# Tail stage: the last quarter's second half of the residual loads and adds moves to the weight staging buffers and the vector engine, with the scalar engine's weight splits and empties reordered

A Trainium2 kernel in raw Bass, reviewed for correctness before it was run.

## The reference

~~~python
import functools
import jax, jax.numpy as jnp
from jax import lax
import numpy as np
D_MODEL = 1024
BATCH = 1
SEQ = 1024
DEPTH = 2
DEC_BATCH = 8
DEC_SEQ = 8
PAST_LEN = 8192
PAGE_SIZE = 128
N_AB_LAYERS = (DEPTH + 1) // 2
N_CD_LAYERS = DEPTH // 2
D_A = D_MODEL // 2
CONV_A = 3
N_HEADS_B = 8
NOPE_DIM = 64
ROPE_DIM = 32
V_DIM = 64
Q_RANK = 384
KV_RANK = 256
ROPE_THETA = 10000.0
Q_BLOCK = 128
D_C = D_MODEL // 2
CONV_C = 31
D_D = D_MODEL // 2
G_D = 8
CHUNK = 128
D_FF = ((8 * D_MODEL // 3 + 255) // 256) * 256
D_IN_AB = 3 * D_A + Q_RANK + KV_RANK + ROPE_DIM
D_MIX_AB = D_A + N_HEADS_B * V_DIM
D_IN_CD = 2 * D_C + 2 * D_D
D_MIX_CD = D_C + D_D
EPS = 1e-6
NEG_INF = -1e30
SCALE_B = (NOPE_DIM + ROPE_DIM) ** -0.5
kernel_name = 'hybrid_shortconv_mla_conformer_gmlp_step'
def rmsnorm(x, g):
    xf = x.astype(jnp.float32)
    y = xf * lax.rsqrt(jnp.mean(xf * xf, axis=-1, keepdims=True) + EPS)
    return (y * g.astype(jnp.float32)).astype(x.dtype)
def layernorm(x, g, b):
    xf = x.astype(jnp.float32)
    xc = xf - jnp.mean(xf, axis=-1, keepdims=True)
    y = xc * lax.rsqrt(jnp.mean(xc * xc, axis=-1, keepdims=True) + EPS)
    return (y * g.astype(jnp.float32) + b.astype(jnp.float32)).astype(x.dtype)
def causal_dwconv(x_hist, w):
    return lax.conv_general_dilated(
        x_hist, w[:, None, :].astype(x_hist.dtype), window_strides=(1,), padding='VALID',
        dimension_numbers=('NWC', 'WIO', 'NWC'), feature_group_count=x_hist.shape[-1])
def rope_tables(pos, dtype):
    inv_freq = ROPE_THETA ** (-jnp.arange(0, ROPE_DIM, 2, dtype=jnp.float32) / ROPE_DIM)
    ang = pos.astype(jnp.float32)[:, None] * inv_freq[None, :]
    return jnp.cos(ang).astype(dtype), jnp.sin(ang).astype(dtype)
def apply_rope(x, cos, sin):
    x1, x2 = jnp.split(x, 2, axis=-1)
    return jnp.concatenate([x1 * cos - x2 * sin, x2 * cos + x1 * sin], axis=-1)
def modulation(c, w_mod, b_mod):
    m = jax.nn.silu(c) @ w_mod + b_mod
    return [q[:, None, :] for q in jnp.split(m, 6, axis=-1)]
def swiglu(h, wg, wu, wd):
    return (jax.nn.silu(h @ wg) * (h @ wu)) @ wd
def mla_scores(q_lat, q_pe, ckv, kpe):
    s = jnp.einsum('bhsr,btr->bhst', q_lat, ckv) + jnp.einsum('bhsk,btk->bhst', q_pe, kpe)
    return s.astype(jnp.float32) * SCALE_B
def prompt_attend(q_lat, q_pe, ckv, kpe):
    b, h, s, r = q_lat.shape
    nb = s // Q_BLOCK
    ql = q_lat.reshape(b, h, nb, Q_BLOCK, r).transpose(2, 0, 1, 3, 4)
    qp = q_pe.reshape(b, h, nb, Q_BLOCK, ROPE_DIM).transpose(2, 0, 1, 3, 4)
    key_pos = jnp.arange(s)
    def block(args):
        qlb, qpb, blk = args
        q_pos = blk * Q_BLOCK + jnp.arange(Q_BLOCK)
        sc = jnp.where(key_pos[None, :] <= q_pos[:, None], mla_scores(qlb, qpb, ckv, kpe), NEG_INF)
        p = jax.nn.softmax(sc, axis=-1).astype(ckv.dtype)
        return jnp.einsum('bhst,btr->bhsr', p, ckv)
    o = lax.map(block, (ql, qp, jnp.arange(nb)))
    return o.transpose(1, 2, 0, 3, 4).reshape(b, h, s, r)
def online_update(carry, sc, v):
    m, l, acc = carry
    m_new = jnp.maximum(m, jnp.max(sc, axis=-1))
    alpha = jnp.exp(m - m_new)
    p = jnp.exp(sc - m_new[..., None])
    l_new = l * alpha + jnp.sum(p, axis=-1)
    acc_new = acc * alpha[..., None] + jnp.einsum('bhst,btr->bhsr', p, v.astype(jnp.float32))
    return (m_new, l_new, acc_new)
def paged_attend(q_lat, q_pe, ckv_new, kpe_new, cache_ckv, cache_kpe, page_table, layer):
    b, h, s, r = q_lat.shape
    init = (jnp.full((b, h, s), NEG_INF, jnp.float32),
            jnp.zeros((b, h, s), jnp.float32),
            jnp.zeros((b, h, s, r), jnp.float32))
    def page_step(carry, pages):
        ck = cache_ckv[layer, pages]
        kp = cache_kpe[layer, pages]
        return online_update(carry, mla_scores(q_lat, q_pe, ck, kp), ck), None
    carry, _ = lax.scan(page_step, init, page_table.T)
    causal = jnp.tril(jnp.ones((s, s), dtype=bool))
    sc = jnp.where(causal, mla_scores(q_lat, q_pe, ckv_new, kpe_new), NEG_INF)
    _, l, acc = online_update(carry, sc, ckv_new)
    return (acc / l[..., None]).astype(q_lat.dtype)
def ab_mixer(h, pos, conv_hist, attend, w_in, conv_w, q_norm, w_q_up, kv_norm, w_kv_up, w_out):
    b, s, _ = h.shape
    proj = h @ w_in
    gate_out, gate_in, xa, cq, ckv, kpe = jnp.split(
        proj, [D_A, 2 * D_A, 3 * D_A, 3 * D_A + Q_RANK, 3 * D_A + Q_RANK + KV_RANK], axis=-1)
    z_hist = jnp.concatenate([conv_hist, gate_in * xa], axis=1)
    ya = gate_out * causal_dwconv(z_hist, conv_w)
    new_conv = z_hist[:, -(CONV_A - 1):]
    cos, sin = rope_tables(pos, h.dtype)
    q = (rmsnorm(cq, q_norm) @ w_q_up).reshape(b, s, N_HEADS_B, NOPE_DIM + ROPE_DIM)
    q_nope = q[..., :NOPE_DIM]
    q_pe = apply_rope(q[..., NOPE_DIM:], cos[:, None, :], sin[:, None, :]).transpose(0, 2, 1, 3)
    ckv = rmsnorm(ckv, kv_norm)
    kpe = apply_rope(kpe, cos, sin)
    w_kv = w_kv_up.reshape(KV_RANK, N_HEADS_B, NOPE_DIM + V_DIM)
    w_uk, w_uv = w_kv[..., :NOPE_DIM], w_kv[..., NOPE_DIM:]
    q_lat = jnp.einsum('bshn,rhn->bhsr', q_nope, w_uk)
    o_lat = attend(q_lat, q_pe, ckv, kpe)
    yb = jnp.einsum('bhsr,rhv->bshv', o_lat, w_uv).reshape(b, s, N_HEADS_B * V_DIM)
    y = jnp.concatenate([ya, yb], axis=-1) @ w_out
    return y, new_conv, ckv, kpe
def chunk_spatial(u, v, w_sp, b_sp, n):
    b, s, _ = v.shape
    wm = jnp.tril(w_sp[:, :n, :n])
    vg = v.reshape(b, s // n, n, G_D, D_D // G_D)
    sv = jnp.einsum('gts,bcsgd->bctgd', wm, vg) + b_sp[:, :n].T[None, None, :, :, None]
    return u * sv.reshape(b, s, D_D)
def cd_mixer(h, conv_hist, chunk_rows, w_in, conv_w, conv_b, ln_c_g, ln_c_b, ln_v_g, ln_v_b,
             w_sp, b_sp, w_out):
    proj = h @ w_in
    a, g, u, v = jnp.split(proj, [D_C, 2 * D_C, 2 * D_C + D_D], axis=-1)
    hist = jnp.concatenate([conv_hist, a * jax.nn.sigmoid(g)], axis=1)
    yc = causal_dwconv(hist, conv_w) + conv_b
    yc = jax.nn.silu(layernorm(yc, ln_c_g, ln_c_b))
    new_conv = hist[:, -(CONV_C - 1):]
    v = layernorm(v, ln_v_g, ln_v_b)
    yd = chunk_spatial(u, v, w_sp, b_sp, chunk_rows)
    y = jnp.concatenate([yc, yd], axis=-1) @ w_out
    return y, new_conv, v
def trunk(x, c, pos, hist_a, hist_c, attend, chunk_rows, p):
    conv_a, ckvs, kpes, conv_c, vds = [], [], [], [], []
    for l in range(DEPTH):
        sh_m, sc_m, g_m, sh_f, sc_f, g_f = modulation(c, p['w_mod'][l], p['b_mod'][l])
        h = rmsnorm(x, p['norm_mix_pre'][l]) * (1 + sc_m) + sh_m
        i = l // 2
        if l % 2 == 0:
            y, na, ckv, kpe = ab_mixer(
                h, pos, hist_a[i], functools.partial(attend, i), p['w_in_ab'][i], p['conv_a_w'][i],
                p['q_norm'][i], p['w_q_up'][i], p['kv_norm'][i], p['w_kv_up'][i], p['w_out_ab'][i])
            conv_a.append(na)
            ckvs.append(ckv)
            kpes.append(kpe)
        else:
            y, nc, vd = cd_mixer(
                h, hist_c[i], chunk_rows, p['w_in_cd'][i], p['conv_c_w'][i], p['conv_c_b'][i],
                p['ln_c_g'][i], p['ln_c_b'][i], p['ln_v_g'][i], p['ln_v_b'][i],
                p['w_spatial'][i], p['b_spatial'][i], p['w_out_cd'][i])
            conv_c.append(nc)
            vds.append(vd)
        x = x + g_m * rmsnorm(y, p['norm_mix_post'][l])
        h = rmsnorm(x, p['norm_ffn_pre'][l]) * (1 + sc_f) + sh_f
        f = swiglu(h, p['w_ffn_gate'][l], p['w_ffn_up'][l], p['w_ffn_down'][l])
        x = x + g_f * rmsnorm(f, p['norm_ffn_post'][l])
    return x, jnp.stack(conv_a), jnp.stack(ckvs), jnp.stack(kpes), jnp.stack(conv_c), jnp.stack(vds)
def setup_inputs(seed: int = 0) -> dict:
    key = jax.random.key(seed)
    def nrm(i, shape, scale):
        return jax.random.normal(jax.random.fold_in(key, i), shape, jnp.float32) * scale
    n_pages = PAST_LEN // PAGE_SIZE
    n_phys = (DEC_BATCH * n_pages * 5) // 4
    perm = jax.random.permutation(jax.random.fold_in(key, 1000), n_phys)
    page_table = perm[: DEC_BATCH * n_pages].reshape(DEC_BATCH, n_pages).astype(jnp.int32)
    na, nc, d = N_AB_LAYERS, N_CD_LAYERS, D_MODEL
    return {
        'x_prompt': nrm(0, (BATCH, SEQ, d), 1.0),
        'x_sample': nrm(1, (DEC_BATCH, DEC_SEQ, d), 1.0),
        'cache_ckv': nrm(2, (na, n_phys, PAGE_SIZE, KV_RANK), 1.0),
        'cache_kpe': nrm(3, (na, n_phys, PAGE_SIZE, ROPE_DIM), 1.0),
        'state_conv_a': nrm(4, (na, DEC_BATCH, CONV_A - 1, D_A), 1.0),
        'state_conv_c': nrm(5, (nc, DEC_BATCH, CONV_C - 1, D_C), 0.5),
        'page_table': page_table,
        'c_prompt': nrm(6, (BATCH, d), 1.0),
        'c_sample': nrm(7, (DEC_BATCH, d), 1.0),
        'w_mod': nrm(8, (DEPTH, d, 6 * d), d ** -0.5),
        'b_mod': nrm(9, (DEPTH, 6 * d), 0.01),
        'norm_mix_pre': 1.0 + nrm(10, (DEPTH, d), 0.05),
        'norm_mix_post': 1.0 + nrm(11, (DEPTH, d), 0.05),
        'norm_ffn_pre': 1.0 + nrm(12, (DEPTH, d), 0.05),
        'norm_ffn_post': 1.0 + nrm(13, (DEPTH, d), 0.05),
        'w_in_ab': nrm(14, (na, d, D_IN_AB), d ** -0.5),
        'conv_a_w': nrm(15, (na, CONV_A, D_A), CONV_A ** -0.5),
        'q_norm': 1.0 + nrm(16, (na, Q_RANK), 0.05),
        'w_q_up': nrm(17, (na, Q_RANK, N_HEADS_B * (NOPE_DIM + ROPE_DIM)), Q_RANK ** -0.5),
        'kv_norm': 1.0 + nrm(18, (na, KV_RANK), 0.05),
        'w_kv_up': nrm(19, (na, KV_RANK, N_HEADS_B * (NOPE_DIM + V_DIM)), KV_RANK ** -0.5),
        'w_out_ab': nrm(20, (na, D_MIX_AB, d), D_MIX_AB ** -0.5),
        'w_in_cd': nrm(21, (nc, d, D_IN_CD), d ** -0.5),
        'conv_c_w': nrm(22, (nc, CONV_C, D_C), CONV_C ** -0.5),
        'conv_c_b': nrm(23, (nc, D_C), 0.01),
        'ln_c_g': 1.0 + nrm(24, (nc, D_C), 0.05),
        'ln_c_b': nrm(25, (nc, D_C), 0.01),
        'ln_v_g': 1.0 + nrm(26, (nc, D_D), 0.05),
        'ln_v_b': nrm(27, (nc, D_D), 0.01),
        'w_spatial': nrm(28, (nc, G_D, CHUNK, CHUNK), CHUNK ** -0.5),
        'b_spatial': 1.0 + nrm(29, (nc, G_D, CHUNK), 0.1),
        'w_out_cd': nrm(30, (nc, D_MIX_CD, d), D_MIX_CD ** -0.5),
        'w_ffn_gate': nrm(31, (DEPTH, d, D_FF), d ** -0.5),
        'w_ffn_up': nrm(32, (DEPTH, d, D_FF), d ** -0.5),
        'w_ffn_down': nrm(33, (DEPTH, D_FF, d), D_FF ** -0.5),
    }
def reference(x_prompt, x_sample, cache_ckv, cache_kpe, state_conv_a, state_conv_c, page_table,
              c_prompt, c_sample, w_mod, b_mod, norm_mix_pre, norm_mix_post, norm_ffn_pre,
              norm_ffn_post, w_in_ab, conv_a_w, q_norm, w_q_up, kv_norm, w_kv_up, w_out_ab,
              w_in_cd, conv_c_w, conv_c_b, ln_c_g, ln_c_b, ln_v_g, ln_v_b, w_spatial, b_spatial,
              w_out_cd, w_ffn_gate, w_ffn_up, w_ffn_down):
    p = {
        'w_mod': w_mod, 'b_mod': b_mod, 'norm_mix_pre': norm_mix_pre,
        'norm_mix_post': norm_mix_post, 'norm_ffn_pre': norm_ffn_pre,
        'norm_ffn_post': norm_ffn_post, 'w_in_ab': w_in_ab, 'conv_a_w': conv_a_w,
        'q_norm': q_norm, 'w_q_up': w_q_up, 'kv_norm': kv_norm, 'w_kv_up': w_kv_up,
        'w_out_ab': w_out_ab, 'w_in_cd': w_in_cd, 'conv_c_w': conv_c_w, 'conv_c_b': conv_c_b,
        'ln_c_g': ln_c_g, 'ln_c_b': ln_c_b, 'ln_v_g': ln_v_g, 'ln_v_b': ln_v_b,
        'w_spatial': w_spatial, 'b_spatial': b_spatial, 'w_out_cd': w_out_cd,
        'w_ffn_gate': w_ffn_gate, 'w_ffn_up': w_ffn_up, 'w_ffn_down': w_ffn_down,
    }
    b_p, s_p, _ = x_prompt.shape
    zeros_a = jnp.zeros((N_AB_LAYERS, b_p, CONV_A - 1, D_A), x_prompt.dtype)
    zeros_c = jnp.zeros((N_CD_LAYERS, b_p, CONV_C - 1, D_C), x_prompt.dtype)
    y_prompt, sa_p, ckv_p, kpe_p, sc_p, _ = trunk(
        x_prompt, c_prompt, jnp.arange(s_p), zeros_a, zeros_c,
        lambda i, ql, qp, ck, kp: prompt_attend(ql, qp, ck, kp), CHUNK, p)
    past_len = page_table.shape[1] * PAGE_SIZE
    s_s = x_sample.shape[1]
    y_sample, sa_s, ckv_s, kpe_s, sc_s, vd_s = trunk(
        x_sample, c_sample, past_len + jnp.arange(s_s), state_conv_a, state_conv_c,
        lambda i, ql, qp, ck, kp: paged_attend(ql, qp, ck, kp, cache_ckv, cache_kpe, page_table, i),
        s_s, p)
    return (y_prompt, y_sample, sa_p, ckv_p, kpe_p, sc_p, sa_s, ckv_s, kpe_s, sc_s, vd_s)
_drawn_inputs = setup_inputs
def setup_inputs(seed=0):
    import zlib
    import numpy as np
    out = dict(_drawn_inputs(seed))
    spreads = {}
    factors = {'cache_ckv': 8.0,
     'cache_kpe': 8.0,
     'q_norm': 8.0,
     'conv_c_b': 8.0,
     'ln_c_g': 5.376,
     'ln_c_b': 8.0,
     'ln_v_b': 6.019}
    for name, (base, spread) in spreads.items():
        noise = np.random.default_rng([zlib.crc32(name.encode()), seed]).standard_normal(out[name].shape)
        drawn = base * np.exp(spread * noise) if base else spread * noise
        out[name] = __import__('jax').numpy.asarray(drawn.astype(out[name].dtype))
    for name, factor in factors.items():
        out[name] = (out[name] * factor).astype(out[name].dtype)
    return out
~~~

## The kernel before

This version passed the check below.

Parts that the change does not touch are left out, as marked.

~~~python
from contextlib import ExitStack
import numpy as np
import concourse.bass as bass
from concourse import mybir
ALU = mybir.AluOpType
ACT = mybir.ActivationFunctionType
AX = mybir.AxisListType
F32 = mybir.dt.float32
F32R = mybir.dt.float32r
I32 = mybir.dt.int32
ds = bass.ds
P = 128
D = 1024
KD = D // P
NPR = 1024
NB, NT = 8, 8
NSA = NB * NT
T = NPR + NSA
Q = T // 4
DA = 512
KA = DA // P
NH, NOPE, ROPE, VD = 8, 64, 32, 64
QR, KR = 384, 256
QH = NOPE + ROPE
PAGE, NPG, PAST = 128, 64, 8192
CONVA, CONVC = 3, 31
GD = 8
CHUNK = 128
FF = 2816
FG = 256
NFG = FF // FG
DIN_AB = 3 * DA + QR + KR + ROPE
DIN_CD = 4 * DA
EPS = 1e-6
SCALE = float(QH) ** -0.5
NEG = -1e30
G4 = 4
NPAIR = NB // 2
HALF_PAGE = PAGE // 2
NG = HALF_PAGE // G4
NQK = 4
C_ID, C_CAUS, C_TRIL, C_DEC, C_SWAP, C_REP, C_BLK, C_FOLD, C_ROW = 0, 128, 256, 384, 640, 672, 736, 744, 754
C_KEY, C_KEYP = 882, 898
NC = 902
R_MIXPRE, R_MIXPOST, R_FFNPRE, R_FFNPOST = 0, 16, 32, 48
R_QN, R_KVN, R_CA, R_CB, R_LG, R_LB, R_VG, R_VB = 64, 67, 69, 81, 85, 89, 93, 97
NPARB = 101
M_SHM, M_SCM, M_GM, M_SHF, M_SCF, M_GF = 0, 8, 16, 24, 32, 40
NM = 48
# ... lines 50 to 56 left out
def apart(eng, passed):
    eng.sem_inc(passed, 1)
class Core:
    def __init__(self, nc, a, o):
# ... lines 61 to 117 left out
def sems(nc, cm, *names):
    made = [nc.alloc_semaphore(f"{n}_{nc.next_id()}") for n in names]
    cm.owned += made
    return made
def tile(nc, cm, name, shape, dt=F32, side="left"):
    return cm.enter_context(nc.sbuf_tensor(f"{name}_{nc.next_id()}", shape, dt, side=side))
# ... lines 124 to 135 left out
class Stream:
    def __init__(self, c, cm, K, KM=P):
        nc = c.nc
        self.c, self.K = c, K
        self.raw = [tile(nc, cm, f"w_raw{u}", [P, K, KM]) for u in range(2)]
        self.w = [tile(nc, cm, f"w_split{u}", [P, 2, K, KM], F32R) for u in range(2)]
        self.loaded = sems(nc, cm, "w_loaded0", "w_loaded1")
# ... lines 143 to 147 left out
    def load(self, sp, u, turn, src, m=P):
        sp.wait_ge(self.lo_done[u], turn + 1)
        apart(sp, self.passed)
        sp.dma_start(self.raw[u][:, :, 0:m], src).then_inc(self.loaded[u], 16)
    def hi(self, act, u, turn, n, m=P):
        act.wait_ge(self.loaded[u], 16 * turn + 16)
        act.wait_ge(self.computed, n + 1)
        act.activation(self.w[u][:, 0, :, 0:m], self.raw[u][:, :, 0:m], ACT.Copy).then_inc(self.hi_done[u], 1)
    def lo(self, pool, u, turn, m=P):
        pool.wait_ge(self.hi_done[u], turn + 1)
        pool.tensor_tensor(self.w[u][:, 1, :, 0:m], self.raw[u][:, :, 0:m], self.w[u][:, 0, :, 0:m].bitcast(F32),
                           ALU.subtract).then_inc(self.lo_done[u], 1)
    def start(self, pe=None, act=None, pool=None):
        if pe is not None:
            pe.sem_inc(self.computed, 2)
        if act is not None:
            act.sem_inc(self.emptied, 2)
        if pool is not None:
            pool.sem_inc(self.lo_done[0], 1)
            pool.sem_inc(self.lo_done[1], 1)
    def products(self, pe, u, turn, n, HS, m=P):
        pe.wait_ge(self.lo_done[u], turn + 2)
# ... lines 170 to 182 left out
NSLOT, NRAW = 6, 2
NGRP = NFG
class Units:
    P1 = 4 * KD
    LAST = 48 * (NGRP - 1)
    SEAM = LAST + 4 * KD
    END = SEAM + 48
# ... lines 190 to 213 left out
def stage_tail(c, HS, l, w_out, spill, nxt, out, ring, split, w_ahead):
    nc = c.nc
    Y = c.Y
    NB6 = 6
    U = Units
    wg_d, wu_d, wd_d = c.w_ffn_gate[l], c.w_ffn_up[l], c.w_ffn_down[l]
    QP = NPR - 3 * Q
    HEND = 8 * (NGRP - 1)
    with Stage(nc) as cm:
        raw = ring[0]
        w = [ring[1][:, u] for u in range(4)]
        w += [tile(nc, cm, f"w_split{u}", [P, 2, KD * P], F32R) for u in range(4, NSLOT)]
        ready = 2
        hid_all = tile(nc, cm, "hid", [P, 4 * T], F32R)
        hid = hid_all[:, :].rearrange("p (a f t) -> p a f t", a=2, f=2)
        slots = [w[u][:, :, :] for u in range(NSLOT)]
        slots += [hid_all[:, u * 2 * KD * P:(u + 1) * 2 * KD * P].rearrange("p (a n) -> p a n", a=2) for u in range(2)]
        sg = tile(nc, cm, "sg", [P, T])
        xc = tile(nc, cm, "x_part", [P, 4, Q])
        tot = tile(nc, cm, "squares_sum", [P, T])
        rs = [tile(nc, cm, f"row_scale{j}", [P, Q]) for j in range(2)]
        sqa = [tile(nc, cm, f"square{u}", [P, Q]) for u in range(2)]
        sqx = tile(nc, cm, "x_square", [P, 2 * Q])
        hs = xc[:, :, :].rearrange("p a q -> p (a q)")[:, 0:KD * NSA].rearrange("p (k n) -> p k n", k=KD)
        w_in = sems(nc, cm, *[f"w_in{u}" for u in range(NRAW + 1)])
        x_in = sems(nc, cm, "x_in0", "x_in1")
        raw = [raw[0], raw[1], sg[:, 0:KD * P]]
        early_raw = {2: 0, 3: 1, 4: 2, 5: 0, 6: 1, 7: 2, 8: 0, 9: 1, 10: 0, 11: 1}
        early_turn = {2: 0, 3: 0, 4: 0, 5: 1, 6: 1, 7: 1, 8: 2, 9: 2, 10: 3, 11: 3}
        early_wait = {5: 3, 6: 4, 7: 5, 8: 6, 9: 7, 10: 9, 11: 10}
        (w_hi, w_lo, computed, freed_act, freed_dve, y_squared, y_added, y_summed, y_root, y_inv, scaled, x_added, x_squared,
         x_acc, x_summed, x_root, x_inv, h_made, h_hi, h_lo, s_step, x_stored) = sems(
            nc, cm, "w_hi", "w_lo", "computed", "freed_act", "freed_dve", "y_squared", "y_added", "y_summed", "y_root", "y_inv",
            "scaled", "x_added", "x_squared", "x_acc", "x_summed", "x_root", "x_inv", "h_made", "h_hi", "h_lo", "s_step", "x_stored")
        sig_done, gated, hid_hi, hid_lo, y_set, f_squared, f_taken, turned, o_copied = sems(
            nc, cm, "sig_done", "gated", "hid_hi", "hid_lo", "y_set", "f_squared", "f_taken", "turned", "o_copied")
        o_out = sems(nc, cm, *[f"o_out{u}" for u in range(4)])
        in_hi, in_lo = sems(nc, cm, "in_hi", "in_lo")
        a_in = sems(nc, cm, "ahead_in0", "ahead_in1")
        a_hi, a_lo, ahead_done, n_lo = sems(nc, cm, "ahead_hi", "ahead_lo", "ahead_done", "next_lo")
        ahead_slot, ahead_raw = CD_SLOT[0:2], sg[:, 0:KD * P]
        sp_passed, = sems(nc, cm, "sp_passed")
        block = cm.enter_context(nc.Block())
        NTO = NPR // P + 1
        xo = [raw[0][:, :], raw[1][:, :], tot[:, 0:D], sg[:, 0:D]]
        x_sum = tot[:, 2 * Q:4 * Q]
        h_first = [sg[:, (2 + u) * Q:(3 + u) * Q] for u in range(2)]
        h_next = [raw[0][:, 2 * Q:3 * Q]] + [raw[1][:, u * Q:(u + 1) * Q] for u in range(3)]
        def square_pair(p, m):
            return sqx[:, :] if m % 2 == 0 else (raw[0][:, 0:2 * Q] if p else sg[:, 2 * Q:4 * Q])
        def y_sum(q):
            return tot[:, (q % 2) * Q:(q % 2 + 1) * Q]
        def bank(n):
            return c.ps[:, n % NB6, 0:Q]
        def qs(q):
            return slice(q * Q, (q + 1) * Q)
        def two(ap):
            return ap.rearrange("p (k n) -> p k n", k=2)
        def src(t):
            if t < KD:
                return w_cols(w_out, t * P)
            f, wt = (t - KD) // 2, (wg_d, wu_d)[(t - KD) % 2]
            return w_cols(wt, f * P)
        def early_slot(t):
            return t if t < KD else t - KD + 2
        def group_src(i, pos):
            if pos in (0, 3):
                return w_cols((wg_d, wu_d)[pos // 3], i * FG)
# ... lines 282 to 286 left out
        def view(u, pos):
            flat = raw[u][:, 0:KD * P]
            return flat if pos in (1, 2) else flat.rearrange("p (k n) -> p k n", k=KD)
        T_LAST = group_tile(NGRP, 0)
# ... lines 291 to 294 left out
        def turn_out(pe, t):
            n = P if t < NTO - 1 else NSA
            q = min(3, (t * P + n - 1) // Q)
            pe.wait_ge(x_added, 16 + 4 * (q + 1))
            if t < 3:
                pe.wait_ge(freed_dve, U.END - U.P1)
# ... lines 301 to 319 left out
        def _(sp):
# ... lines 321 to 330 left out
            def load_x(p, q, i):
                n = 16 * p + 4 * q + i
                if n >= 2:
                    sp.wait_ge(x_added, n - 1)
                if p == 1 and q == 0 and i == 0:
                    sp.wait_ge(x_stored, 64)
                    sp.wait_ge(h_lo, 33)
                sp.dma_start(xc[:, 2 * (i % 2):2 * (i % 2) + 2, :], spill[:, 2 * i:2 * i + 2, qs(q)]
                             ).then_inc(x_in[i % 2], 16)
            def store_x(p, q):
                sp.wait_ge(x_added, 16 * p + 4 * q + 4)
                sp.dma_start(spill[:, :, qs(q)], Y[:, :, qs(q)]).then_inc(x_stored, 16)
            def store_out(t):
                sp.wait_ge(o_copied, t + 1)
                n = P if t < NTO - 1 else NSA
                dst = c.y_prompt[0, t * P:(t + 1) * P, :] if n == P else c.y_sample.rearrange("b t d -> (b t) d")
                sp.dma_start(dst, xo[t % 4][0:n, :]).then_inc(o_out[t % 4], 16)
            for t in range(ready, KD + 2):
                early_load(t)
            for q in range(4):
                if q == 3:
                    for t in range(KD + 2, KD + 4):
                        early_load(t)
                for i in range(4):
                    load_x(0, q, i)
                store_x(0, q)
            with sp.Fori(1, NGRP) as i:
                for pos in range(6):
                    load(group_tile(i, pos), group_src(i, pos), pos, pos % 2)
            for f in range(2):
                load(T_LAST + f, wd_d[(NGRP - 1) * FG + f * P:(NGRP - 1) * FG + (f + 1) * P, :], 1, f)
            for q in range(4):
                for i in range(4):
                    load_x(1, q, i)
                    if out and q == 3 and i == 1:
                        for t in range(3):
                            store_out(t)
                if nxt:
                    store_x(1, q)
                if nxt and q == 1:
                    sp.wait_ge(computed, U.final(3, 3) + 1)
                    sp.wait_ge(hid_lo, HEND + 8)
                    for u in range(2):
# ... lines 374 to 515 left out
        def _(act):
            def to_hi(t, slot, u, turn, done):
                if done is not None:
                    act.wait_ge(computed, done)
                act.wait_ge(w_in[u], 16 * turn + 16)
                act.activation(slots[slot][:, 0, :], raw[u][:, :], ACT.Copy).then_inc(w_hi, 1)
            def early_hi(t):
                to_hi(t, early_slot(t), early_raw[t], early_turn[t], U.mix(early_slot(t), 3) + 1 if t >= KD else None)
            def empty(d, q):
                n = U.mix(d, q)
                act.wait_ge(computed, n + 1)
                if d == 0:
                    if q >= 2:
                        act.wait_ge(y_summed, q - 1)
                    dst = y_sum(q)
                else:
                    m = 7 * q + d - 1
                    if m >= 2:
                        act.wait_ge(y_added, m - 1)
                    dst = sqa[m % 2][:, :]
                act.activation(dst, bank(n), ACT.Square, scale=D ** -0.5).then_inc(y_squared, 1)
                g = c.mod[:, NM * l + M_GM + d, 0:1]
                if q < 3:
                    act.activation(Y[:, d, qs(q)], bank(n), ACT.Copy, scale=g).then_inc(freed_act, 1)
                else:
                    act.activation(Y[:, d, 3 * Q:NPR], bank(n)[:, 0:QP], ACT.Copy, scale=g)
                    act.activation(Y[:, d, NPR:T], bank(n)[:, QP:Q], ACT.Copy).then_inc(freed_act, 1)
            def square_x(p, q, i):
                j = 4 * p + q
                act.wait_ge(x_added, 4 * j + i + 1)
                if i == 0:
                    if j >= 1:
                        act.wait_ge(x_summed, j)
                    dst = x_sum
                else:
                    m = 3 * j + i - 1
                    if m >= 2:
                        act.wait_ge(x_acc, 4 * ((m - 2) // 3) + (m - 2) % 3 + 1)
                    if p == 0 and m % 2 and q >= 1:
                        act.wait_ge(h_lo, 8 * q)
                    if m == 1:
                        act.wait_ge(w_lo, KD)
                    if p == 1 and m % 2 and m < 14:
                        act.wait_ge(w_lo, T_LAST + 2)
                    dst = square_pair(p, m)
                act.activation(two(dst), Y[:, 2 * i:2 * i + 2, qs(q)], ACT.Square, scale=D ** -0.5).then_inc(x_squared, 1)
            def root_y(p, q):
                if p == 0:
                    act.wait_ge(y_summed, q + 1)
                    if q >= 1:
                        act.wait_ge(scaled, 2 * q)
                else:
                    act.wait_ge(f_taken, 8 * q + 8)
                    act.wait_ge(scaled, 8 + 8 * q)
                act.activation(rs[0][:, :], c.ps[:, 6, 0:Q], ACT.Sqrt, bias=c.eps[:, 0:1]).then_inc(y_root, 1)
            def root_x(p, q):
# ... lines 572 to 602 left out
            def input_high(q):
                m = KA if q else 2
                for a in range(0, KD, m):
                    act.activation(HS[:, 0, a:a + m, qs(q)], Y[:, a:a + m, qs(q)], ACT.Copy).then_inc(in_hi, 1)
            act.sem_inc(w_hi, ready)
            if split:
                input_high(0)
            for t in range(ready, 3):
                early_hi(t)
            for d in range(KD):
                if split and d < 3:
                    input_high(d + 1)
                empty(d, 0)
                if d + 3 < KD:
                    early_hi(d + 3)
            for q in range(1, 4):
                empty(0, q)
                root_y(0, q - 1)
                empty(1, q)
                empty(2, q)
                square_x(0, q - 1, 0)
                square_x(0, q - 1, 1)
                empty(3, q)
                square_x(0, q - 1, 2)
                square_x(0, q - 1, 3)
                empty(4, q)
                empty(5, q)
                if q == 3:
                    early_hi(KD)
                empty(6, q)
                if q == 3:
                    early_hi(KD + 1)
                root_x(0, q - 1)
                for k in range(4):
                    high(q - 1, k)
                empty(7, q)
                for k in range(4, KD):
                    high(q - 1, k)
            early_hi(KD + 2)
            early_hi(KD + 3)
            def first_sigmoid(f, q):
                h, n = 2 * q + f, U.first(2 * f, q)
                if f == 0 and q >= 2:
                    act.wait_ge(h_lo, 33)
                sigmoid(h, q, n, n, h if f else None)
            def to_hi_group(i, pos, done):
                to_hi(None, pos, pos % 2, i * 3 + (1 + pos // 2), done)
            first_sigmoid(0, 0)
            hidden(0, 0, 0)
            root_y(0, 3)
            first_sigmoid(1, 0)
            for i in range(3):
                square_x(0, 3, i)
            hidden(1, 1, 0)
            square_x(0, 3, 3)
            first_sigmoid(0, 1)
            root_x(0, 3)
# ... lines 660 to 763 left out
                    if not out_by_dve(t):
                        copy_out(act, t)
        @block.gpsimd
        def _(pool):
            def to_lo(t, slot, u):
                pool.wait_ge(w_hi, t + 1)
                pool.tensor_tensor(slots[slot][:, 1, :], raw[u][:, :], slots[slot][:, 0, :].bitcast(F32), ALU.subtract
                                   ).then_inc(w_lo, 1)
            def early_lo(t):
                to_lo(t, early_slot(t), early_raw[t])
            def add_y(d, q):
                m = 7 * q + d - 1
                pool.wait_ge(y_squared, 8 * q + d + 1)
                if m >= 1:
                    pool.wait_ge(y_added, m)
                pool.tensor_tensor(y_sum(q), y_sum(q), sqa[m % 2][:, :], ALU.add).then_inc(y_added, 1)
            def add_x(p, q, i):
                pool.wait_ge(x_in[i % 2], 16 * ((16 * p + 4 * q + i) // 2) + 16)
                pool.wait_ge(scaled, 2 * q + i // 2 + 1 if p == 0 else 8 + 8 * q + 2 * i + 2)
                y = Y[:, 2 * i:2 * i + 2, qs(q)]
                pool.tensor_tensor(y, y, xc[:, 2 * (i % 2):2 * (i % 2) + 2, :], ALU.add).then_inc(x_added, 1)
            def low(q, k):
                n = Q if q < 3 else QP
                pool.wait_ge(h_hi, 33 + 8 * q + k + 1)
                pool.tensor_tensor(HS[:, 1, k, q * Q:q * Q + n], h_next[k % 4][:, 0:n],
                                   HS[:, 0, k, q * Q:q * Q + n].bitcast(F32), ALU.subtract).then_inc(h_lo, 1)
            def ahead_low(u):
                wt = slots[ahead_slot[u]]
                pool.wait_ge(a_hi, u + 1)
                pool.tensor_tensor(wt[:, 1, :], ahead_raw, wt[:, 0, :].bitcast(F32), ALU.subtract).then_inc(a_lo, 1)
            pool.sem_inc(w_lo, ready)
            for t in range(ready, 3):
                early_lo(t)
            for d in range(KD):
                if d >= 1:
# ... lines 799 to 802 left out
                add_y(1, q)
                add_x(0, q - 1, 0)
                add_x(0, q - 1, 1)
                add_y(2, q)
                add_x(0, q - 1, 2)
                add_x(0, q - 1, 3)
                add_y(3, q)
                add_y(4, q)
                if q == 3:
                    early_lo(KD)
                add_y(5, q)
                if q == 3:
                    early_lo(KD + 1)
                add_y(6, q)
                add_y(7, q)
            early_lo(KD + 2)
            early_lo(KD + 3)
            for i in range(4):
                add_x(0, 3, i)
            with pool.Fori(1, NGRP) as i:
                for pos in range(6):
                    to_lo(group_tile(i, pos), pos, pos % 2)
            for f in range(2):
                to_lo(T_LAST + f, 1 + f, f)
            for q in range(3):
                for i in range(4):
                    add_x(1, q, i)
                if nxt and q == 1:
                    ahead_low(0)
                if nxt and q < 2:
                    for k in range(KD):
                        low(q, k)
                if nxt and q == 1:
                    ahead_low(1)
            for i in range(4):
                add_x(1, 3, i)
            if nxt:
# ... lines 840 to 842 left out
        def _(dve):
# ... lines 844 to 859 left out
                dve.reciprocal(rs[0][:, :], rs[0][:, :]).then_inc(y_inv, 1)
                if q == 3:
                    gate_samples(p, M_GF if p else M_GM)
                    dve.wait_ge(s_step, 4 * p + 1)
                dve.wait_ge(y_inv, j + 1)
            def scale_four(q, half):
                y = Y[:, 4 * half:4 * half + 4, qs(q)]
                dve.tensor_tensor(y, y, rs[0][:, :].unsqueeze(1).broadcast_to([P, 4, Q]), ALU.mult).then_inc(scaled, 1)
            def scale_one(q, k):
                n = Q if q < 3 else QP
                y = Y[:, k, qs(q)]
                g = c.mod[:, NM * l + M_GF + k, 0:1]
                ins = dve.scalar_tensor_tensor(out=y[:, 0:n], in0=y[:, 0:n], scalar=g, in1=rs[0][:, 0:n],
                                               op0=ALU.mult, op1=ALU.mult)
                if q == 3:
                    ins = dve.tensor_tensor(y[:, n:Q], y[:, n:Q], rs[0][:, n:Q], ALU.mult)
                ins.then_inc(scaled, 1)
            def sum_pair(p, q, i):
                j = 4 * p + q
                dve.wait_ge(x_squared, 4 * j + i + 1)
                if i > 1:
                    dve.wait_ge(x_acc, 4 * j + i - 1)
                dve.tensor_tensor(x_sum, x_sum, square_pair(p, 3 * j + i - 1), ALU.add).then_inc(x_acc, 1)
            def fold(p, q):
                j = 4 * p + q
                dve.wait_ge(x_acc, 4 * j + 3)
                dve.tensor_tensor(x_sum[:, 0:Q], x_sum[:, 0:Q], x_sum[:, Q:2 * Q], ALU.add).then_inc(x_acc, 1)
            def invert_x(p, q):
                j = 4 * p + q
                dve.wait_ge(x_root, j + 1)
                dve.reciprocal(rs[1][:, :], rs[1][:, :]).then_inc(x_inv, 1)
                dve.wait_ge(x_inv, j + 1)
                if q == 3:
                    layer, part, shift = nxt if p else (l, M_SCF, M_SHF)
                    step = Link(dve, s_step, 4 * p + 1)
# ... lines 895 to 930 left out
            def up(h, f, q, n, b, g):
# ... lines 932 to 934 left out
                dve.wait_ge(gated, h + 1)
                dve.sem_inc(freed_dve, 1)
                dve.wait_ge(hid_hi, h + 1)
                dve.tensor_tensor(hid[:, 1, f, qs(q)], sg[:, qs(q)], hid[:, 0, f, qs(q)].bitcast(F32), ALU.subtract
# ... lines 939 to 951 left out
                invert_y(0, q)
                scale_four(q, 0)
                scale_four(q, 1)
                for i in range(1, 4):
                    sum_pair(0, q, i)
                fold(0, q)
                invert_x(0, q)
                make(q, 0)
                for k in range(1, KD):
                    make(q, k)
                    low(q, k - 1)
                low(q, KD - 1)
            first_gate(0, 0)
            first_up(0, 0)
            invert_y(0, 3)
            scale_four(3, 0)
            scale_four(3, 1)
            first_gate(1, 0)
            sum_pair(0, 3, 1)
            sum_pair(0, 3, 2)
            first_up(1, 0)
            sum_pair(0, 3, 3)
            fold(0, 3)
            first_gate(0, 1)
            first_up(0, 1)
            invert_x(0, 3)
            first_gate(1, 1)
            make(3, 0)
            for k in range(1, 4):
                make(3, k)
                low(3, k - 1)
            low(3, 3)
            first_up(1, 1)
            make(3, 4)
            for k in range(5, KD):
# ... lines 987 to 1023 left out
            def finish(d, q):
# ... lines 1025 to 1027 left out
                dve.wait_ge(y_set, 8 * q + d + 1)
                dve.sem_inc(freed_dve, 1)
            for d in range(KD):
                for q in range(4):
# ... lines 1032 to 1119 left out
MW = 512
NPANEL = 2 * 6 * D // MW
NFIRST = 4
CP = 32
KS = KA - 1
# ... lines 1125 to 1131 left out
def stage_begin(c, X, spill, x_spilled):
    nc = c.nc
    with Stage(nc) as cm:
# ... lines 1135 to 1142 left out
        XT = NPR // P
# ... lines 1144 to 1151 left out
        c_in, par_in, ones_set, sig, act_in, c_turned, c_set, page_set, par_turned, par_set, rows_set = sems(
            nc, cm, "c_in", "par_in", "ones_set", "sig", "silu_c", "c_turned", "c_set", "page_set", "par_turned", "par_set",
            "rows_set")
        x_in = sems(nc, cm, "x_in0", "x_in1", "x_in2", "x_in3", "xs_in")
        w_in = sems(nc, cm, "w_in0", "w_in1")
        p_in = sems(nc, cm, *[f"panel_in{u}" for u in range(NFIRST)])
# ... lines 1158 to 1172 left out
        XH = XT // 2
# ... lines 1174 to 1178 left out
        def _(sp):
# ... lines 1180 to 1187 left out
            sp.dma_start(page_nat[:, :], c.page_table).then_inc(par_in, 16)
            sp.wait_ge(x_in[1], 16)
            for u in range(2):
                sp.dma_start(panel[u], w_cols(c.w_mod[0], u * MW, MW)).then_inc(p_in[u], 16)
# ... lines 1192 to 1199 left out
            sp.wait_ge(x_set, XT + 1)
            sp.dma_start(spill[:, KS:KD, :], X[:, KS:KD, :]).then_inc(x_spilled, 16)
        @block.gpsimd
        def _(pool):
# ... lines 1204 to 1211 left out
        def _(act):
            for v in range(4):
                src = c.x_prompt[0, v * 2 * P:(v + 1) * 2 * P, :].rearrange("(t p) d -> p t d", p=P)
                act.dma_start(x_nat[:, 2 * v:2 * v + 2, :], src).then_inc(x_in[v], 16)
            act.dma_start(xs_nat[:, :], c.x_sample.rearrange("b t d -> (b t) d")).then_inc(x_in[4], 16)
            act.wait_ge(c_in, 48)
            act.activation(csg[:, :], cn[:, :], ACT.Sigmoid).then_inc(sig, 1)
            for t in range(XT + 1):
                n = held(t)
                act.wait_ge(x_in[t // 2], 16)
                if t >= 1:
                    act.wait_ge(squared, t)
# ... lines 1224 to 1246 left out
        def _(pe):
            pe.wait_ge(c_in, 48)
            for t in range(XT + 1):
                n = held(t)
                pe.wait_ge(x_in[t // 2], 16)
                if t >= 2:
                    pe.wait_ge(x_set, t - 1)
# ... lines 1254 to 1350 left out
FRONT = ([("cq", s) for s in range(3)] + [("ckv", s) for s in range(2)] + [("kpe", 0)]
# ... lines 1352 to 1358 left out
def stage_front(c, HS, ya, cq, ckv, kq, tab, ctok, spill, x_spilled):
    nc = c.nc
    X = c.Y
    w_d = c.w_in_ab[0]
    QP = NPR - 3 * Q
    NFT = len(FRONT)
    NSL, NBK = 4, 5
    N = 4 * NFT
    NTL = NPR // P + 1
# ... lines 1368 to 1372 left out
    NPL = NPANEL - NFIRST
# ... lines 1374 to 1380 left out
    with Stage(nc) as cm:
        raw, w, rs = c.raw_front, c.w_front, c.x_scale
        pan = [tile(nc, cm, f"w_mod_half{u}", [P, 4, MW]) for u in range(2)]
        tg = tile(nc, cm, "gate_in", [P, T])
# ... lines 1385 to 1420 left out
        def _(sp):
            def load(t):
                if t >= 4:
                    sp.wait_ge(w_lo, t - 3)
                sp.dma_start(raw[t % 2][:, :].rearrange("p (k n) -> p k n", k=KD), w_cols(w_d, front_column(t))
                             ).then_inc(w_in[t % 2], 16)
            def load_panel(h):
# ... lines 1428 to 1445 left out
            load_panel(1)
            sp.dma_start(spill[:, 0:KS, :], X[:, 0:KS, :]).then_inc(x_out, 16)
            for n in range(N + 2):
                if n in half_at:
# ... lines 1450 to 1538 left out
        def _(act):
# ... lines 1540 to 1548 left out
            def to_hi(t):
                if t >= 4:
                    act.wait_ge(computed, hi_after[t] + 1)
                act.wait_ge(w_in[t % 2], 16 * (t // 2 - 1) + 16)
                act.activation(w[t % NSL][:, 0, :], raw[t % 2][:, :], ACT.Copy).then_inc(w_hi, 1)
            def empty(n):
                t, q = units[n]
                kind, s = FRONT[t]
# ... lines 1557 to 1571 left out
                elif kind == "kpe":
                    act.activation(kq[64:96, qs(q)], bank(n)[96:128], ACT.Copy).then_inc(kpe_set, 1)
                    act.wait_ge(kpe_set, q + 1)
                    act.sem_inc(freed_act, 1)
                else:
                    if s == 0:
# ... lines 1578 to 1602 left out
            for n in range(N + 2):
# ... lines 1604 to 1609 left out
                if n < N:
# ... lines 1611 to 1617 left out
                    if by_act[n]:
                        empty(n)
                    for t in range(4, NFT):
                        if hi_after[t] == n:
                            to_hi(t)
        @block.gpsimd
        def _(pool):
# ... lines 1625 to 1629 left out
            def to_lo(t):
                pool.wait_ge(w_hi, t - 1)
                pool.tensor_tensor(w[t % NSL][:, 1, :], raw[t % 2][:, :], w[t % NSL][:, 0, :].bitcast(F32), ALU.subtract
                                   ).then_inc(w_lo, 1)
            def add(n):
# ... lines 1635 to 1654 left out
        def _(dve):
# ... lines 1656 to 1700 left out
            STEPS = 6
            def conv(j):
# ... lines 1703 to 1712 left out
                step(dve.tensor_copy(last[:, j, 2:18].rearrange("p (b k) -> p b k", k=2), zs[:, :, 8:10]))
                dve.sem_inc(last_set, 1)
                dve.tensor_scalar(yj[:, 0:NPR], z[:, 0:NPR], tap(2), None, ALU.mult)
                step(dve.tensor_scalar(samples(yj), zs[:, :, 2:10], tap(2), None, ALU.mult))
                for d in (1, 2):
                    dve.scalar_tensor_tensor(out=yj[:, d:NPR], in0=z[:, 0:NPR - d], scalar=tap(2 - d),
                                             in1=yj[:, d:NPR], op0=ALU.mult, op1=ALU.add)
                    step(dve.scalar_tensor_tensor(out=samples(yj), in0=zs[:, :, 2 - d:10 - d], scalar=tap(2 - d),
                                                  in1=samples(yj), op0=ALU.mult, op1=ALU.add))
            def empty(n):
                t, q = units[n]
                kind, s = FRONT[t]
# ... lines 1725 to 1740 left out
            for n in range(N + 2):
# ... lines 1742 to 1771 left out
                if n < N and not by_act[n]:
                    empty(n)
            dve.wait_ge(p_set, NPL)
            scale_parts(dve, c, 0, (M_GM, M_SCF, M_GF))
# ... lines 1776 to 1778 left out
class FirstPages:
    def __init__(self, c, cm):
# ... lines 1781 to 1794 left out
        self.first_in = nc.alloc_semaphore("first_pages_in")
        self.slots_in = [nc.alloc_semaphore(f"pages_in{u}") for u in range(3)]
        self.kpe_in = nc.alloc_semaphore("first_kpe_in")
        self.q_in = nc.alloc_semaphore("first_q_in")
        self.turned = nc.alloc_semaphore("pages_turned")
        self.kturned = nc.alloc_semaphore("kpe_turned")
# ... lines 1801 to 1824 left out
def stage_attention(c, cq, ckv, kq, tab, yb, qlat, qpe, first):
    nc = c.nc
    NQ = NPR // P
    NU = NH * NQ
# ... lines 1829 to 2135 left out
def stage_paged(c, ckv, ctok, qlat, qpe, yb, ring, w_next, first):
    nc = c.nc
    R = NH * NT
    G = NPAIR * NG
    H = G // 2
    NH_ = NG // 2
    W = 2 * G4 * P
    NCH = KR // 32
    with Stage(nc) as cm:
        NPB = 7
# ... lines 2146 to 2158 left out
        AHEAD = (3, 4)
# ... lines 2160 to 2176 left out
        S_ = c.ps[:, 0:4, 0:KR]
        PT_ = c.ps[:, 4:6, :]
        O_ = [c.ps[:, 6 + u, 0:KR] for u in range(2)]
# ... lines 2180 to 2400 left out
CD_SLOT = (0, 3, 2, 1)
CD_AHEAD = 5
CD_ORDER = (2, 3, 0, 1)
CD_TILES = [(kind, j) for j in range(KA) for kind in ("g", "a")] + [("v", s) for s in CD_SLOT] + [("u", s) for s in CD_SLOT]
CD_COLUMN = {"a": 0, "g": DA, "u": 2 * DA, "v": 3 * DA}
NTL = NPR // P + 1
TOKENS = [NTL - 1] + list(range(NTL - 1))
CD_UNITS = ([(kind, 0, q) for q in range(4) for kind in ("g", "a")]
# ... lines 2409 to 2411 left out
CD_AT = {u: n for n, u in enumerate(CD_UNITS)}
TAPS_P = (10, 11, 12, 13)
TAPS_V = tuple(CONVC - n for n in TAPS_P)
def stage_cd(c, HS, ring, w_next):
# ... lines 2416 to 2418 left out
    NBK = 5
    N = len(CD_UNITS)
    NV, NU = CD_AT["v", TOKENS[0], 0], CD_AT["u", 0, CD_ORDER[0]]
    NS = CD_AT["s", TOKENS[0], 0]
# ... lines 2423 to 2425 left out
    HALF = NPR // 2
# ... lines 2427 to 2436 left out
    adds_all = adds_before[-1]
    raw, wall = ring
    rows = {t: P if t < NTL - 1 else NSA for t in range(NTL)}
    def last_use(t):
# ... lines 2441 to 2479 left out
    with Stage(nc) as cm:
# ... lines 2481 to 2493 left out
        Y = c.Y
# ... lines 2495 to 2527 left out
        MEAN = {NS + 2: 0, NS + 6: 1, NU + 6: 2, NU + 7: 3}
        VAR = {NU + 4: (0, 1), NU + 10: (2,), NU + 12: (3,)}
        CENTRE = {NS + 2: 0, NS + 6: 1, NU + 7: 2, NU + 8: 3}
        SCALE = {NU + 6: 0, NU + 7: 1, NU + 12: 2, NU + 13: 3}
        GATED = {NU + 9: 0, NU + 11: 1, NU + 14: 2}
        LOW_D = {NU + 8: 0, NU + 11: 1, NU + 15: 2}
        VAR_BANK = (7, 5, 7, 6)
        LATE = len(products) - TAPS_P[3] + 4
        squares = [prod[0][:, :], prod[1][:, :], pacc[1][:, :], zl[:, :]]
        sigmoids = [vn[:, :, :].rearrange("p t d -> p (t d)")[:, q * T:(q + 1) * T] for q in range(4)]
        TURN = {16: 0, 21: 1}
        REPEAT_AT, ROW_SUMS_AT, LAST_AT, LAST_OUT_AT = 26, 30, NV + 4, NV + 6
        @block.sync
        def _(sp):
            def load(t):
# ... lines 2543 to 2547 left out
                else:
                    src = w_cols(w_next, (t - len(CD_TILES)) * P)
                sp.dma_start(raw[t % 2][:, :].rearrange("p (k n) -> p k n", k=KD), src).then_inc(w_in[t % 2], 16)
            load(2)
            load(3)
# ... lines 2553 to 2575 left out
        def _(pe):
# ... lines 2577 to 2665 left out
            def variance(i):
# ... lines 2667 to 2675 left out
                pe.matmul(c.ps[:, VAR_BANK[i], 0:Q], c.ones[:, :], squares[i][:, 0:Q], start=True, stop=True).then_inc(ln_var, 1)
            pe.sem_inc(computed, CD_AHEAD)
            for n in range(CD_AHEAD, N):
                if n in TURN:
# ... lines 2680 to 2703 left out
        def _(act):
            def to_hi(t):
                if t >= 4:
                    act.wait_ge(computed, hi_after[t] + 1)
                act.wait_ge(w_in[t % 2], 16 * (t // 2))
                act.activation(wall[:, slot(t), 0, :], raw[t % 2][:, :], ACT.Copy).then_inc(w_hi, 1)
            def product(m):
                j, i, h = products[m]
# ... lines 2712 to 2748 left out
            def normalise(i):
# ... lines 2750 to 2758 left out
                act.wait_ge(v_norm, i + 1)
                act.sem_inc(freed_act, 1)
            def square(i):
                act.wait_ge(centred, i + 1)
# ... lines 2763 to 2791 left out
            def high_c(i):
# ... lines 2793 to 2795 left out
                act.activation(HS[:, 0, 0:KA, qs(q)], Y[:, 0:KA, qs(q)], ACT.Copy).then_inc(c_hi, 1)
            act.sem_inc(w_hi, 2)
            for n in range(NU):
                if n == 2:
# ... lines 2800 to 2862 left out
        def _(pool):
            def to_lo(t):
                pool.wait_ge(w_hi, t + 1)
                pool.tensor_tensor(wall[:, slot(t), 1, :], raw[t % 2][:, :], wall[:, slot(t), 0, :].bitcast(F32), ALU.subtract
                                   ).then_inc(w_lo, 1)
            def add(m):
# ... lines 2869 to 2891 left out
            def sum_three(h):
# ... lines 2893 to 2897 left out
                pool.tensor_tensor(ysum[:, e], ysum[:, e], Y[:, 2, e], ALU.add).then_inc(ln_added, 1)
            pool.sem_inc(w_lo, 2)
            to_lo(2)
            for n in range(NS):
# ... lines 2902 to 3120 left out
def build(nc, a, o):
    c = Core(nc, a, o)
    c.n_phys = a["cache_ckv"].shape[1]
    spill = nc.dram_tensor("x_spill", (P, KD, T), F32).ap()
    with ExitStack() as cm:
        c.ps = cm.enter_context(nc.psum_tensor("ps", [P, 8, 512], F32))
# ... lines 3127 to 3149 left out
        with ExitStack() as sc:
# ... lines 3151 to 3153 left out
            with ExitStack() as fr:
# ... lines 3155 to 3158 left out
                x_spilled = nc.alloc_semaphore("x_spilled")
                stage_begin(c, c.Y, spill, x_spilled)
                tab = tile(nc, tables, "rope", [P, T], side="right")
                HS = tile(nc, fr, "HS_in", [P, 2, KD, T], F32R, side="right")
                stage_front(c, HS, ya, cq, ckv, kq, tab, ctok, spill, x_spilled)
            yb = c.Y[:, KA:KD, :]
            qlat = tile(nc, sc, "q_lat", [P, 2, NB, NH, NT])
# ... lines 3166 to 3171 left out
        HS = tile(nc, cm, "HS", [P, 2, KD, T], F32R, side="right")
        ahead = [w_cols(c.w_in_cd[0], CD_COLUMN[kind] + P * j) for kind, j in CD_TILES[0:2]]
        stage_tail(c, HS, 0, c.w_out_ab[0], spill, (1, M_SCM, M_SHM), False, ring, True, ahead)
        stage_cd(c, HS, ring, c.w_out_cd[0])
        stage_tail(c, HS, 1, c.w_out_cd[0], spill, None, True, ring, False, None)
def shape_constants():
    k = np.zeros((P, NC), np.float32)
# ... lines 3179 to 3198 left out
    pos = np.concatenate([np.arange(NPR), np.tile(PAST + np.arange(NT), NB)]).astype(np.float32)
    inv = (np.float32(10000.0) ** (-np.arange(0, ROPE, 2, dtype=np.float32) / np.float32(ROPE))).astype(np.float32)
    ang = (pos[None, :] * inv[:, None]).astype(np.float64)
    rope = np.stack([np.tile(np.cos(ang), (2, 1)), np.concatenate([-np.sin(ang), np.sin(ang)])]).astype(np.float32)
    return k, rope
OUTS = [("y_prompt", (1, NPR, D)), ("y_sample", (NB, NT, D)), ("new_a_p", (1, 1, CONVA - 1, DA)),
# ... lines 3205 to 3207 left out
def program(nc, arrays):
    a = {n: nc.dram_tensor(n + "_in", v.shape, mybir.dt.from_np(v.dtype), kind="ExternalInput").ap()
         for n, v in arrays.items()}
    o = {n: nc.dram_tensor(n + "_out", s, F32, kind="ExternalOutput").ap() for n, s in OUTS}
# ... lines 3212 to 3222 left out
~~~

## The change

The end of the mix phase in `stage_tail` is shortened. For the last token quarter, row pairs 2 and 3 of x are loaded into the idle weight staging buffers `raw[0]` and `raw[1]`. The vector engine then adds them while Pool adds pairs 0 and 1. The scalar engine takes `empty(7, q)` and the last two early weight splits sooner, so those buffers come free earlier. Pool credits the two late adds to `x_added`, so later counts stay as they were.

~~~diff
--- before.py
+++ after.py
@@ -236,8 +236,10 @@
         sqx = tile(nc, cm, "x_square", [P, 2 * Q])
         hs = xc[:, :, :].rearrange("p a q -> p (a q)")[:, 0:KD * NSA].rearrange("p (k n) -> p k n", k=KD)
         w_in = sems(nc, cm, *[f"w_in{u}" for u in range(NRAW + 1)])
         x_in = sems(nc, cm, "x_in0", "x_in1")
+        late_in = sems(nc, cm, "late_in0", "late_in1")
+        x_late, = sems(nc, cm, "x_late")
         raw = [raw[0], raw[1], sg[:, 0:KD * P]]
         early_raw = {2: 0, 3: 1, 4: 2, 5: 0, 6: 1, 7: 2, 8: 0, 9: 1, 10: 0, 11: 1}
         early_turn = {2: 0, 3: 0, 4: 0, 5: 1, 6: 1, 7: 1, 8: 2, 9: 2, 10: 3, 11: 3}
         early_wait = {5: 3, 6: 4, 7: 5, 8: 6, 9: 7, 10: 9, 11: 10}
@@ -260,8 +262,10 @@
         h_first = [sg[:, (2 + u) * Q:(3 + u) * Q] for u in range(2)]
         h_next = [raw[0][:, 2 * Q:3 * Q]] + [raw[1][:, u * Q:(u + 1) * Q] for u in range(3)]
         def square_pair(p, m):
             return sqx[:, :] if m % 2 == 0 else (raw[0][:, 0:2 * Q] if p else sg[:, 2 * Q:4 * Q])
+        def late_x(i):
+            return raw[i - 2][:, 0:2 * Q]
         def y_sum(q):
             return tot[:, (q % 2) * Q:(q % 2 + 1) * Q]
         def bank(n):
             return c.ps[:, n % NB6, 0:Q]
@@ -350,10 +354,14 @@
             for q in range(4):
                 if q == 3:
                     for t in range(KD + 2, KD + 4):
                         early_load(t)
-                for i in range(4):
+                for i in range(2 if q == 3 else 4):
                     load_x(0, q, i)
+                if q == 3:
+                    for i in range(2, 4):
+                        sp.wait_ge(w_lo, KD + 1 + i)
+                        sp.dma_start(two(late_x(i)), spill[:, 2 * i:2 * i + 2, qs(3)]).then_inc(late_in[i - 2], 16)
                 store_x(0, q)
             with sp.Fori(1, NGRP) as i:
                 for pos in range(6):
                     load(group_tile(i, pos), group_src(i, pos), pos, pos % 2)
@@ -541,9 +549,12 @@
                     act.activation(Y[:, d, 3 * Q:NPR], bank(n)[:, 0:QP], ACT.Copy, scale=g)
                     act.activation(Y[:, d, NPR:T], bank(n)[:, QP:Q], ACT.Copy).then_inc(freed_act, 1)
             def square_x(p, q, i):
                 j = 4 * p + q
-                act.wait_ge(x_added, 4 * j + i + 1)
+                if j == 3 and i >= 2:
+                    act.wait_ge(x_late, i - 1)
+                else:
+                    act.wait_ge(x_added, 4 * j + i + 1)
                 if i == 0:
                     if j >= 1:
                         act.wait_ge(x_summed, j)
                     dst = x_sum
@@ -632,15 +643,17 @@
                 empty(6, q)
                 if q == 3:
                     early_hi(KD + 1)
                 root_x(0, q - 1)
+                empty(7, q)
+                if q == 3:
+                    early_hi(KD + 2)
                 for k in range(4):
                     high(q - 1, k)
-                empty(7, q)
+                if q == 3:
+                    early_hi(KD + 3)
                 for k in range(4, KD):
                     high(q - 1, k)
-            early_hi(KD + 2)
-            early_hi(KD + 3)
             def first_sigmoid(f, q):
                 h, n = 2 * q + f, U.first(2 * f, q)
                 if f == 0 and q >= 2:
                     act.wait_ge(h_lo, 33)
@@ -777,9 +790,9 @@
                 if m >= 1:
                     pool.wait_ge(y_added, m)
                 pool.tensor_tensor(y_sum(q), y_sum(q), sqa[m % 2][:, :], ALU.add).then_inc(y_added, 1)
             def add_x(p, q, i):
-                pool.wait_ge(x_in[i % 2], 16 * ((16 * p + 4 * q + i) // 2) + 16)
+                pool.wait_ge(x_in[i % 2], 16 * ((16 * p + 4 * q + i) // 2) + 16 * (1 - p))
                 pool.wait_ge(scaled, 2 * q + i // 2 + 1 if p == 0 else 8 + 8 * q + 2 * i + 2)
                 y = Y[:, 2 * i:2 * i + 2, qs(q)]
                 pool.tensor_tensor(y, y, xc[:, 2 * (i % 2):2 * (i % 2) + 2, :], ALU.add).then_inc(x_added, 1)
             def low(q, k):
@@ -816,10 +829,12 @@
                 add_y(6, q)
                 add_y(7, q)
             early_lo(KD + 2)
             early_lo(KD + 3)
-            for i in range(4):
+            for i in range(2):
                 add_x(0, 3, i)
+            pool.wait_ge(x_late, 2)
+            pool.sem_inc(x_added, 2)
             with pool.Fori(1, NGRP) as i:
                 for pos in range(6):
                     to_lo(group_tile(i, pos), pos, pos % 2)
             for f in range(2):
@@ -873,8 +888,13 @@
                                                op0=ALU.mult, op1=ALU.mult)
                 if q == 3:
                     ins = dve.tensor_tensor(y[:, n:Q], y[:, n:Q], rs[0][:, n:Q], ALU.mult)
                 ins.then_inc(scaled, 1)
+            def add_late(i):
+                dve.wait_ge(late_in[i - 2], 16)
+                dve.wait_ge(scaled, 8)
+                y = Y[:, 2 * i:2 * i + 2, qs(3)]
+                dve.tensor_tensor(y, y, two(late_x(i)), ALU.add).then_inc(x_late, 1)
             def sum_pair(p, q, i):
                 j = 4 * p + q
                 dve.wait_ge(x_squared, 4 * j + i + 1)
                 if i > 1:
@@ -965,8 +985,10 @@
             first_up(0, 0)
             invert_y(0, 3)
             scale_four(3, 0)
             scale_four(3, 1)
+            for i in range(2, 4):
+                add_late(i)
             first_gate(1, 0)
             sum_pair(0, 3, 1)
             sum_pair(0, 3, 2)
             first_up(1, 0)
~~~

## The check

The check is the build for the chip, then a run in the instruction-level simulator with its race detector on. The run must end, and the outputs must be finite and agree with the reference within bounds. The ways it can end:

A. it passes
B. a data race: two accesses to the same memory (SBUF, PSUM or DRAM) that nothing orders, a PSUM bank conflict among them
C. a semaphore race: a wait that different increments can meet, or an increment or clear that is not ordered with a wait and can change what the wait sees
D. deadlock or hang: instructions wait on each other for ever, whether the build finds the cycle, the simulator stops, or the run times out
E. NaN or inf turns up in an output or on the way
F. wrong values: finite, but they differ from the reference by more than the check allows
G. a read of memory that was never written or still holds another tile's data, or an access out of bounds
H. the build refuses the kernel: no space, an operand or instruction that the hardware rules do not allow, or a check of the builder such as low-precision accumulation
I. the chip stops the program with an error

## The review, before the run

**`raw[0]` and `raw[1]` as x buffers: safe.**
- Tiles 10 and 11 are the last early users (`early_raw` 10→0, 11→1). With `ready = 2`, their low parts bring `w_lo` to 11 and 12. `sp.wait_ge(w_lo, KD + 1 + i)` asks for exactly 11 and 12.
- The scalar engine's reads come before those, through `w_hi`.
- The next writer is the first group load. In SP order it follows `store_x(0, 3)`, which waits for `x_added` 16. That value includes Pool's credit, which follows `x_late` 2, so both DVE reads are over.
- In the code shown, `h_next` and the `raw[0]` square buffer belong to the second pass.

**`x_in` counts: safe.** The first pass now puts 7 loads on each semaphore instead of 8. For n = 16 the old wait was 144. The new one is 16·8 + 0 = 128, which is 7 + 1 loads. `late_in` gets one DMA each and a wait of 16.

**Spill in DRAM: safe.** The late reads of `qs(3)` finish before `x_late`, hence before the store's `x_added` 16.

**Y: late half safe.** `add_late` waits for `scaled` 8, its own engine's last scale. `square_x` for pairs 2 and 3 waits for `x_late` 1 and 2.

**Deadlock: none found.**
- `early_hi(KD + 2)` needs `w_in[0]` 64. That load needs `w_lo` 9 and SP past `store_x(0, 2)`, which needs `x_added` 12. Pool reaches both inside the q = 3 trip, using empties already issued.
- `early_hi(KD + 3)` needs `w_lo` 10, which follows `early_hi(KD + 1)`.
- `empty(7, q)` needs `y_added` up to `add_y(5, q)` and mix unit (7, q). Nothing shown makes either depend on `high(q - 1, ...)`.
- `add_late` needs `w_lo` 12, which Pool reaches before any wait on `x_late`.

**Shapes and numerics: safe.** `two(late_x(i))` is [P, 2, 272] fp32 inside a 1024-wide row, and the sum is the same.

**`x_added`: the doubtful place.** Pool issues `add_x(0, 3, 0)` and `add_x(0, 3, 1)`, each raising `x_added` by 1 on completion. Then it runs:

`pool.wait_ge(x_late, 2)`
`pool.sem_inc(x_added, 2)`

The bare increment is a sequencer operation. The Trainium skill's PSUM page says such an increment does not signal that earlier engine instructions completed.

The kernel respects this elsewhere: `act.wait_ge(kpe_set, q + 1)` before `act.sem_inc(freed_act, 1)`, and `dve.wait_ge(y_set, ...)` before `dve.sem_inc(freed_dve, 1)`. Here no wait covers Pool's own two adds.

Does `x_late` 2 imply those adds? It follows `late_in`, `scaled` 8 and SP order. SP last waited for `x_added` 12 (`load_x(0, 3, 1)`, n = 13) and then only for `w_lo` 11 and 12. Both low parts precede the adds on Pool, so no path leads from either add to `x_late`.

From 12, the credit alone can therefore bring `x_added` to 14. `square_x(0, 3, 0)` waits for 13 and `square_x(0, 3, 1)` for 14. Either wait can be met by the credit instead of its add, and the scalar engine would then square Y before or during Pool's addition. The wait for 16 is sound, because it needs every increment.

Timing gives little cover. Pool's adds can start at `scaled` 7, and each covers 544 elements per partition. In the same interval DVE does 1088 elements and then two adds of 544 on a faster engine. A late DMA may hide the overlap, but it does not create the order. `pool.wait_ge(x_added, 14)` before the credit would close it.

The remaining doubt is whether the detector treats a completion increment and a later sequencer increment on one engine as ordered.

Chances: A 26%, B 9%, C 56%, D 4%, E 1%, F 2%, G 1%, H 1%, I 0%.

Forecast: C

## The result

The version failed with a semaphore race.

~~~text
SemaphoreRace: Pool (I-16069) increments semaphore 120:x_added_11772 from 14 to 16 and is not ordered after Activation (I-15391)'s wait for it >= 13, which can be met by Pool (I-16064) (incremented it to 13) and also by this update: on hardware the wait may pass after either.
~~~

## The repair

A later version passed the same check. Against the failing version:

~~~diff
--- before.py
+++ after.py
@@ -827,18 +827,19 @@
                 if q == 3:
                     early_lo(KD + 1)
                 add_y(6, q)
                 add_y(7, q)
             early_lo(KD + 2)
             early_lo(KD + 3)
             for i in range(2):
                 add_x(0, 3, i)
             pool.wait_ge(x_late, 2)
+            pool.wait_ge(x_squared, 14)
             pool.sem_inc(x_added, 2)
             with pool.Fori(1, NGRP) as i:
                 for pos in range(6):
                     to_lo(group_tile(i, pos), pos, pos % 2)
             for f in range(2):
                 to_lo(T_LAST + f, 1 + f, f)
             for q in range(3):
                 for i in range(4):
                     add_x(1, q, i)
~~~

## Why

**The fault.** `x_added` has two kinds of increment around the end of the first pass. `add_x` raises it on completion: `pool.tensor_tensor(y, y, xc[...], ALU.add).then_inc(x_added, 1)`. The change adds a bare credit for the two adds that DVE now does:

`pool.wait_ge(x_late, 2)`
`pool.sem_inc(x_added, 2)`

**The arithmetic.** Quarters 0 to 2 of the first pass bring `x_added` to 12. `add_x(0, 3, 0)` and `add_x(0, 3, 1)` bring it to 13 and 14, and the credit brings it to 16.

The scalar engine still waits for two of these values in `square_x`, through `act.wait_ge(x_added, 4 * j + i + 1)` with j = 3. The wait is 13 for pair 0 and 14 for pair 1. Pairs 2 and 3 were moved to `x_late`.

**Why nothing orders them.** The wait in front of the credit is for DVE's two late adds. Those depend on `late_in` and `scaled`. SP issues the late loads after waiting for `x_added` 12 in `load_x(0, 3, 1)` and for `w_lo` 11 and 12. None of this comes after the completion of `add_x(0, 3, 0)` or `add_x(0, 3, 1)`, or after the scalar engine's waits for 13 and 14.

From 12, a credit of 2 alone gives 14, so either wait could be met by the credit instead of the add it stands for.

**The message.** In the simulated run the credit took the semaphore "from 14 to 16", so both adds had already been counted. The objection is to the missing order: the update "is not ordered after Activation (I-15391)'s wait for it >= 13". That wait can be met by I-16064, the increment to 13, "and also by this update". By its threshold, I-15391 is the wait in `square_x(0, 3, 0)`, and I-16064 is the completion of `add_x(0, 3, 0)`.

In the version before, all four counts of the quarter came from Pool's adds by `then_inc`. There was no separate credit.

**The repair.** It is one line before the credit: `pool.wait_ge(x_squared, 14)`. `square_x` raises `x_squared` by 1 each time. Quarters 0 to 2 give 12, so 14 is the completion of `square_x(0, 3, 1)`.

By then the scalar engine has passed both waits. With the credit held back, it could pass them only because Pool's two adds had completed. The credit can no longer meet 13 or 14, and it can only supply counts 15 and 16.

This cures the fault, since the squares now always follow their adds. `pool.wait_ge(x_late, 2)` stays necessary, because the credit also tells `store_x(0, 3)` that the late adds are done.

The wait adds no cycle. The waits inside `square_x(0, 3, 0)` and `square_x(0, 3, 1)` are for `x_added` 13 and 14, `x_summed` 3, `x_acc` 10 and `h_lo` 24. These belong to Pool's adds already issued or to earlier quarters. The repaired version passed.

**What has nothing to do with it.** The new `x_in` formula, `late_in`, the borrowed `raw` buffers and the moved `empty(7, q)` and `early_hi` calls were left as they were, and the repaired version passed with them.

**Not settled.** Whether the detector would accept `pool.wait_ge(x_added, 14)`, the review's proposal, was not run. That wait would put the credit after both adds, but not after the scalar engine's waits, which is the order the message names as missing. The cost in time of the repair's wait is not shown.

## On a chip

It could do harm: the Trainium skill's PSUM page says a bare semaphore operation on the sequencer does not wait for earlier engine instructions to complete, so the credit could release the scalar engine while Pool's adds were in flight. It could then square Y without all of the residual for pairs 0 and 1 of the last quarter, and the row scale would come out wrong with no error. That rests on the page and the code; in the simulated run both adds had been counted before the credit, and no chip run is shown.

## The review in hindsight

The review forecast C and named the place. The deciding step was to look for a path instead of trusting program order on Pool: "so no path leads from either add to `x_late`". It joined this with the arithmetic "From 12, the credit alone can therefore bring `x_added` to 14", set against the waits for 13 and 14 that `square_x` still makes.

One point about the remedy stays open. The review said `pool.wait_ge(x_added, 14)` "would close it". It treated the fault as an order between the credit and Pool's own adds. The message states it as an order between the credit and the waiter: the update is not ordered after Activation's wait. The proposed line gives the first order and not the second. It would keep the credit behind the adds, so the data hazard would go, but whether the check would pass is not run. In the version before, nothing in the code shown orders Pool's later completion increments, to 14, 15 and 16, after the wait for 13 either, and that version passed.

The message bears on the doubt left at the end. The credit was counted after both adds, going from 14 to 16, and it was reported all the same. For this bare increment, coming later on the same engine was not enough.

## What to carry to other kernels

When part of the work behind a counting semaphore moves to another engine and a bare increment makes up the count, list every wait whose threshold lies below the total. For each one, check that the make-up increment cannot meet it in place of the intended increment. One way to put the credit after those waits is to wait on what the waiter signals after it has passed, as `x_squared` does here; the work that the credit stands for still needs its own wait, as with `x_late`. Without a covering wait or an explicit drain before it, a bare semaphore increment does not show that earlier instructions of the same engine have completed.
